# A change to a kernel

A Trainium2 kernel in Tile. Each change is traced through the code before it is run; then its result is given, and at the end why.

## The inputs

From the reference program:

~~~python
D_MODEL = 1024
BATCH = 1
SEQ = 1024
DEPTH = 1
HG_EXPAND = 128
HG_HEADS = D_MODEL // HG_EXPAND
HG_DK = HG_EXPAND
HG_DV = D_MODEL // HG_HEADS
HG_QK = HG_HEADS * HG_DK
HG_WIDTH = HG_HEADS * HG_DV
HG_CHUNK = 64
RET_HEADS = D_MODEL // 256
RET_DK = D_MODEL // RET_HEADS
RET_DV = 2 * RET_DK
RET_QK = RET_HEADS * RET_DK
RET_WIDTH = RET_HEADS * RET_DV
RET_CHUNK = 128
ROPE_BASE = 10000.0
D_FF = 4 * D_MODEL
DEEPNORM_ALPHA = (2 * DEPTH) ** 0.25
DEEPNORM_BETA = (8 * DEPTH) ** -0.25
LN_EPS = 1e-5
HEAD_NORM_EPS = 1e-6
ADA_SCALE = 0.1
IN_SIZES = (HG_QK, HG_QK, HG_WIDTH, HG_WIDTH,
            RET_QK, RET_QK, RET_WIDTH, RET_WIDTH,
            D_MODEL, D_MODEL)
IN_WIDTH = sum(IN_SIZES)
kernel_name = "hgrn2_retention_gated_hybrid_deepnorm_adaln"
_drawn_inputs = setup_inputs
def setup_inputs(seed: int = 0) -> dict:
    key = jax.random.key(seed)
    ks = jax.random.split(key, 20)
    f32 = jnp.float32
    def nrm(k, shape, scale):
        return jax.random.normal(k, shape, f32) * scale
    x = nrm(ks[0], (BATCH, SEQ, D_MODEL), 1.0)
    c = nrm(ks[1], (BATCH, D_MODEL), 1.0)
    positions = jnp.broadcast_to(jnp.arange(SEQ, dtype=jnp.int32), (BATCH, SEQ))
    lb_logits = nrm(ks[2], (DEPTH, HG_QK), 0.5)
    w_ada = nrm(ks[3], (DEPTH, D_MODEL, 6 * D_MODEL), ADA_SCALE * D_MODEL ** -0.5)
    b_ada = nrm(ks[4], (DEPTH, 6 * D_MODEL), 0.01)
    w_in = nrm(ks[5], (DEPTH, D_MODEL, IN_WIDTH), D_MODEL ** -0.5)
    w_pa = nrm(ks[6], (DEPTH, HG_WIDTH, D_MODEL), HG_WIDTH ** -0.5)
    w_pb = nrm(ks[7], (DEPTH, RET_WIDTH, D_MODEL), RET_WIDTH ** -0.5)
    w_o = nrm(ks[8], (DEPTH, D_MODEL, D_MODEL), DEEPNORM_BETA * D_MODEL ** -0.5)
    ln1_g = 1.0 + nrm(ks[9], (DEPTH, D_MODEL), 0.02)
    ln1_b = nrm(ks[10], (DEPTH, D_MODEL), 0.02)
    w_up = nrm(ks[11], (DEPTH, D_MODEL, D_FF), D_MODEL ** -0.5)
    b_up = nrm(ks[12], (DEPTH, D_FF), 0.02)
    w_down = nrm(ks[13], (DEPTH, D_FF, D_MODEL), DEEPNORM_BETA * D_FF ** -0.5)
    b_down = nrm(ks[14], (DEPTH, D_MODEL), 0.02)
    ln2_g = 1.0 + nrm(ks[15], (DEPTH, D_MODEL), 0.02)
    ln2_b = nrm(ks[16], (DEPTH, D_MODEL), 0.02)
    return {"x": x, "c": c, "positions": positions, "lb_logits": lb_logits,
            "w_ada": w_ada, "b_ada": b_ada, "w_in": w_in, "w_pa": w_pa, "w_pb": w_pb,
            "w_o": w_o, "ln1_g": ln1_g, "ln1_b": ln1_b, "w_up": w_up, "b_up": b_up,
            "w_down": w_down, "b_down": b_down, "ln2_g": ln2_g, "ln2_b": ln2_b}
def setup_inputs(seed=0):
    import zlib
    import numpy as np
    out = dict(_drawn_inputs(seed))
    spreads = {}
    factors = {'b_ada': 4.632,
     'ln1_g': 2.721,
     'ln1_b': 2.771,
     'b_up': 4.681,
     'b_down': 18.06,
     'ln2_g': 8.215,
     'ln2_b': 8.181}
    for name, (base, spread) in spreads.items():
        noise = np.random.default_rng([zlib.crc32(name.encode()), seed]).standard_normal(out[name].shape)
        drawn = base * np.exp(spread * noise) if base else spread * noise
        out[name] = __import__('jax').numpy.asarray(drawn.astype(out[name].dtype))
    for name, factor in factors.items():
        out[name] = (out[name] * factor).astype(out[name].dtype)
    return out
~~~

## The kernel

This version passes the check below. Parts that the changes do not touch are left out, as marked.

~~~python
import math
from contextlib import ExitStack
from itertools import chain, islice
import numpy as np
import concourse.bass as bass
import concourse.tile as tile
from concourse import mybir
F32 = mybir.dt.float32
F32R = mybir.dt.float32r
I32 = mybir.dt.int32
U8 = mybir.dt.uint8
AF = mybir.ActivationFunctionType
# ... lines 13 to 15 left out
P = 128
# ... lines 17 to 19 left out
HH = 8
RH = 4
# ... lines 22 to 26 left out
C_HQ, C_HF, C_HI, C_HG = 0, 1024, 2048, 3072
# ... lines 28 to 30 left out
N_ROWS = 112
S_SHIFT1, S_SCALE1, S_GATE1, S_SHIFT2, S_SCALE2, S_GATE2 = range(6)
K_ID, K_CAUSAL, K_THETA, K_VSC, K_OSC = 0, 128, 256, 257, 289
N_CONST = 321
DOWN_TAIL = 8
# ... lines 36 to 46 stand in the diff
    c = np.zeros((P, N_CONST), np.float32)
    c[:, K_ID:K_ID + P] = np.eye(P, dtype=np.float32)
    j = np.arange(P)[:, None]
    i = np.arange(P)[None, :]
    c[:, K_CAUSAL:K_CAUSAL + P] = (i >= j).astype(np.float32)
# ... lines 52 to 54 left out
    lg = np.log1p(-np.exp2(np.float32(-5.0) - np.arange(RH, dtype=np.float32))).astype(np.float32)
    for h in range(RH):
# ... lines 57 to 64 left out
    for n, s in enumerate(H_SIZES):
        half, quad = j // s % 4, j // (4 * s) == r // (2 * s)
        for i, f in enumerate((r // s % 2 * 2, 1, 0)):
            o = P + 64 + 384 * n + 128 * i
            m[:, o:o + 64] = m[:, o + 64:o + 128] = (half == f) & quad
    return c, m
def weave(a, b, na, nb):
    da = db = False
    ia = ib = 0
    while not (da and db):
        if not da and (db or ia * nb <= ib * na):
            ia += 1
            da = next(a, a) is a
        elif not db:
            ib += 1
            db = next(b, b) is b
def mix(*parts):
    order = sorted((a + (b - a) * (i + 0.5) / n, j) for j, (g, n, a, b) in enumerate(parts) for i in range(n))
    for _, j in order:
        next(parts[j][0], None)
def drain(g):
    for _ in g:
        pass
LINE = 256
class Pool:
    def __init__(self, pool):
        self.pool = pool
    def tile(self, shape, dtype=F32, **kw):
        n, size = math.prod(shape[1:]), 1 if dtype == U8 else 4
        full = -(-n * size // LINE) * LINE // size
        if full == n:
            return self.pool.tile(list(shape), dtype, **kw)
        t = self.pool.tile([shape[0], full], dtype, **kw)[:, :n]
        return t if len(shape) == 2 else t.rearrange("p (a b) -> p a b", a=shape[1])
class Trunk:
# ... lines 100 to 115 stand in the diff
    def pool(self, name, side=None, stack=None, **kw):
        p = (stack or self.ctx).enter_context(self.tc.tile_pool(name=name, bufs=1, side=side, **kw))
        return p if kw else Pool(p)
    def ps(self, tag, shape=(P, 512)):
        bufs = {"d": 3, "a": 2, "b": 1, "c": 2}[tag]
        t = self.psum.tile([P, 512], F32, tag="ps_" + tag, bufs=bufs, name=self.uid("ps" + tag))
        return t[:shape[0], :shape[1]]
    def e2(self, dt=F32):
        return self.xp.tile([P, 512], dt, tag="e", bufs=N_SMALL, name=self.uid("e"))
    def e4(self, dt=F32):
        return self.xp.tile([P, T], dt, tag="fk", bufs=4, name=self.uid("fk"))
    def ut(self, dt=F32R, k=4):
        t = self.up.tile([P, 2048], dt, tag="U", bufs=N_LARGE, name=self.uid("U"))
        return t.rearrange("p (k t) -> p k t", k=k)
    def ublk(self, k, half):
        hi, lo = self.cb[("B11", "B12", "B21", "B22")[2 * (k // 4) + half]]
        return hi[:, k % 4], lo[:, k % 4]
    def split(self, hi, lo, src):
        self.nc.scalar.activation(hi, src, AF.Copy)
        self.nc.vector.tensor_tensor(lo, src, hi.bitcast(F32), op=ALU.subtract)
# ... lines 136 to 142 left out
    def spec_T(self, w, r0, c0, key, place=("w", "w")):
        tiles = []
        for t in (0, 1):
            ops = []
            for i in (0, 1):
                src = (lambda a, t=t: a[:, :, t * P:(t + 1) * P])
                ops.append(((lambda d, i=i: d.rearrange("p (k c) -> p k c", k=8)[:, 4 * i:4 * i + 4, :]), i, src))
# ... lines 150 to 153 left out
    def in_turn(self, a, b):
        (pa, ta), (pb, tb) = a, b
        tb = [(key, place, [(d, i + len(pa), s) for d, i, s in ops]) for key, place, ops in tb]
        return pa + pb, [ta[0], tb[0], ta[1], tb[1]]
    def specs_S(self, groups):
        V = self.nc.vector
# ... lines 160 to 188 left out
        V = self.nc.vector
# ... lines 190 to 303 left out
    def dense_T(self, wh, wl, half, rhs=None, tag="d"):
        rhs = rhs or self.ublk
        pd = self.ps(tag)
# ... lines 307 to 317 left out
        V = self.nc.vector
# ... lines 319 to 340 left out
    def et(self):
        return self.ev.tile([P, 512], F32, tag="e", bufs=self.e_bufs, name=self.uid("e"))
# ... lines 343 to 346 left out
    def seven(self, groups):
        V = self.nc.vector
        Z = self.ps("c")
        self.product(Z, groups[0][0], "A12", "B21", True)
        for g, (key, use) in enumerate(groups):
# ... lines 352 to 355 left out
            X = self.ps("d")
# ... lines 357 to 359 left out
            Y = self.ps("a")
# ... lines 361 to 376 left out
    def seven_rows(self, groups):
        V = self.nc.vector
# ... lines 379 to 394 left out
        for g, (key, use) in enumerate(groups):
            x1 = [self.keep(b) for b in Z]
            X = four("dddb")
# ... lines 398 to 400 left out
            Y = Z
# ... lines 402 to 421 left out
    def use_rows(self, dst, silu):
        def use(m, half, tt, src, bank):
            n = 4 * half + tt
            t = src
            if silu:
                t = self.et()
                self.nc.scalar.activation(t, src, AF.Sigmoid)
                self.nc.vector.tensor_tensor(t, t, src, op=ALU.mult)
            elif bank:
                t = self.keep(src)
            self.nc.gpsimd.dma_start(dst[m][n * P:n * P + P, :], t)
        return use
    def consts(self):
# ... lines 435 to 456 left out
        sg = self.small[:, 24:32]
        nc.scalar.activation(sg, c, AF.Sigmoid)
        self.cond = self.small[:, 32:40]
        nc.vector.tensor_tensor(self.cond, c, sg, op=ALU.mult)
# ... lines 461 to 480 left out
        self.lb = self.small[:, 56:64]
        nc.vector.tensor_tensor(self.lb, e, e, op=ALU.subtract)
        self.omlb = self.small[:, 64:72]
# ... lines 484 to 496 left out
    def start(self):
# ... lines 498 to 539 left out
        def turn(k, hf):
# ... lines 541 to 546 left out
            nc.scalar.activation(u, pt, AF.Identity,
                                 scale=self.mod[:, S_SCALE1 * 8 + k:S_SCALE1 * 8 + k + 1],
                                 bias=self.mod[:, S_SHIFT1 * 8 + k:S_SHIFT1 * 8 + k + 1])
# ... lines 550 to 556 left out
        banks = [[self.ps("d"), self.ps("d")], [self.ps("d"), self.ps("a")], [self.ps("a"), self.ps("b")]]
        ada(1)
        done = 1
        for k in range(KT):
# ... lines 561 to 563 left out
            for hf in (0, 1):
# ... lines 565 to 568 left out
                for (wh, wl), bk in zip(wt, banks):
                    self.mm3(bk[hf], wh[:, k], wl[:, k], *self.ublk(k, hf), k == 0, False)
            if k >= 4 and k < 7:
                next(combos)
        for j, ((wh, wl), bk) in enumerate(zip(wt, banks)):
# ... lines 574 to 579 left out
        return banks, combos
    def start_end(self, banks, combos):
        nc = self.nc
        nc.gpsimd.dma_start(self.mask8, self.i["k_mask"])
        for m in range(4):
            if m == 3:
                wh, wl = self.W(("gb", 1, 1))
                banks.append([])
            for hf in (0, 1):
                if m == 3:
                    banks[3].append(self.dense_T(wh, wl, hf))
                sg = self.wp.tile([P, 512], F32, tag="gate", bufs=2, name=self.uid("gate"))
                nc.scalar.activation(sg, banks[m][hf], AF.Sigmoid)
                nc.gpsimd.dma_start(self.gb_d[m][:, hf * 512:hf * 512 + 512], sg)
        drain(combos)
    def use_gate(self, dst, silu):
        def use(m, half, src, bank):
            nc = self.nc
            t = self.et()
            nc.scalar.activation(t, src, AF.Sigmoid)
            if silu:
# ... lines 601 to 606 stand in the diff
            if m == 0:
                kept[half] = src
                return
            V = self.nc.vector
            sl = slice(half * 512, half * 512 + 512)
            pe, po = kept[half], src
            cos, sin = self.cos[:, sl], self.sin[:, sl]
            t = [self.et() for _ in range(3)]
            V.tensor_tensor(t[0], pe, cos, op=ALU.mult)
            V.tensor_tensor(t[1], pe, sin, op=ALU.mult)
            V.tensor_tensor(t[2], po, sin, op=ALU.mult)
            V.tensor_tensor(t[0], t[0], t[2], op=ALU.subtract)
            V.tensor_tensor(pe, po, cos, op=ALU.mult)
            V.tensor_tensor(t[1], t[1], pe, op=ALU.add)
            for e in (0, 1):
                self.nc.gpsimd.dma_start(dst[e * P:(e + 1) * P, sl], t[e])
        return use
    def reload(self):
        t = self.ut(F32)
        self.nc.sync.dma_start(t.rearrange("p k t -> p (k t)"), self.b12_d)
        yield from self.combine("B12", t)
    def h_dense(self, p):
        self.hst[p] = [dict(), dict()]
        self.h_values(p)
        for hd in (0, 1):
            for what in ("hq", "hf"):
# ... lines 633 to 640 stand in the diff
        s = self.hst[p][hd]
        wh, wl = self.W((what, p, hd))
        if what == "hq":
            s["q"] = self.hq[hd]
        elif what == "hf":
            s["f"], s["k"] = self.e4(), self.e4()
        for hf in (0, 1):
            sl = slice(hf * 512, hf * 512 + 512)
            pd = self.dense_T(wh, wl, hf)
            if what == "hf":
                nc.scalar.activation(s["f"][:, sl], pd, AF.Sigmoid)
                nc.scalar.activation(s["k"][:, sl], pd, AF.Sigmoid, scale=-1.0)
                nc.scalar.activation(s["f"][:, sl], s["f"][:, sl], AF.Identity,
                                     scale=self.omlb[:, h:h + 1], bias=self.lb[:, h:h + 1])
            else:
                sg = self.e2()
                nc.scalar.activation(sg, pd, AF.Sigmoid)
                pr, sr = (a.rearrange("p (b two) -> p two b", two=2) for a in (pd, sg))
                nc.vector.scalar_tensor_tensor(s["q"][:, 0:2, hf * 256:hf * 256 + 256], pr, self.omlb[:, h:h + 1], sr,
                                               op0=ALU.mult, op1=ALU.mult)
            yield
    def h_values(self, p):
        v = self.hv[p % 2]
        self.hst[p][0]["v"] = self.hst[p][1]["v"] = v
        c0 = p % 2 * 256
        self.nc.sync.dma_start(v, self.hi_d[p // 2][:, c0:c0 + 256].rearrange("(t p) c -> p t c", p=P))
    def h_rec(self, p, hd):
        nc = self.nc
        h = 2 * p + hd
        s = self.hst[p][hd]
        q, f, k, v = s["q"], s["f"], s["k"], s["v"]
        S = [self.hS[(2 * h + hf) % len(self.hS)] for hf in (0, 1)]
        V = nc.vector
        fv = f.rearrange("p (b two) -> p two b", two=2)
# ... lines 675 to 687 left out
        X = self.hX
# ... lines 689 to 695 left out
        for ln, sz in enumerate(H_SIZES):
            B = T // (4 * sz)
# ... lines 698 to 709 left out
            for bk in range(4):
# ... lines 711 to 726 left out
                for j, (dst, src) in enumerate(((Sv[:, :, 1::2], pv[:, :, 0, 0::2]), (Sv[:, :, 2:4], pv[:, :, :, 1]),
                                                (Sv[:, :, 2:4], pv[:, :, 1, 0::2]))):
                    o = P + 64 + 384 * ln + 128 * j
                    V.copy_predicated(dst, self.mask8[:, o:o + 128].rearrange("p (b two s) -> p b two s", two=2, s=sz), src)
# ... lines 731 to 739 left out
        for hf in (0, 1):
            g = self.e2()
            nc.sync.dma_start(g, self.hg_d[h][:, hf * 512:hf * 512 + 512])
            pb = self.ps("b")
            for c in range(4):
                cs = slice(hf * 512 + c * P, hf * 512 + c * P + P)
                nc.tensor.transpose(pb[:, c * P:(c + 1) * P], k[:, cs], self.ident)
            kt = self.e2()
            nc.scalar.activation(kt, pb, AF.Copy)
            ob, sq = (self.e2().rearrange("p (c e) -> p c e", c=4) for _ in (0, 1))
            ms = self.xp.tile([P, 4], F32, tag="ms", bufs=2, name=self.uid("ms"))
            for c in range(4):
                n = 4 * hf + c
                cs = slice(n * P, n * P + P)
                vn = v[:, n, hd * P:(hd + 1) * P]
# ... lines 755 to 758 left out
                nc.scalar.activation(ob[:, c, :], po, AF.Copy)
                nc.scalar.activation(sq[:, c, :], ob[:, c, :], AF.Square, accum_out=ms[:, c:c + 1])
                if n < 7:
# ... lines 762 to 765 left out
                        nc.vector.tensor_copy(ns, pu)
                    else:
                        nc.vector.scalar_tensor_tensor(ns, state, Dt[:, n:n + 1], pu, op0=ALU.mult, op1=ALU.add)
                    state = ns
                yield
# ... lines 771 to 784 stand in the diff
        for c in range(4):
            r = nc.tensor.transpose(pb[:, c * P:(c + 1) * P], ob[:, c, :], self.ident)
            if c == 0:
                self.tc.keep_in_program_order(r)
# ... lines 789 to 801 stand in the diff
        for m in ms:
            wh, wl = self.W((what, m // 2, m % 2))
            for hf in (0, 1):
                pd = self.dense_T(wh, wl, hf)
                sg = self.e2()
                nc.scalar.activation(sg, pd, AF.Sigmoid)
                nc.gpsimd.dma_start(dst[m][:, hf * 512:hf * 512 + 512], sg)
                yield
    def h_merge(self):
        nc = self.nc
        o = []
        for e in range(KT):
            t = self.wr.tile([P, 1024], F32, tag="raw", bufs=4, name=self.uid("ohr"))
            nc.sync.dma_start(t, self.oh_d[e])
            o.append(self.ut(k=2))
            self.split(o[e][:, 0], o[e][:, 1], t)
        yield
        rhs = lambda k, half: (o[k][:, 0, half * 512:half * 512 + 512], o[k][:, 1, half * 512:half * 512 + 512])
        for m in range(KT):
            wh, wl = self.W(("pa", m // 2, m % 2))
            for hf in (0, 1):
                sl = slice(hf * 512, hf * 512 + 512)
                sg = self.e2()
                nc.sync.dma_start(sg, self.ga_d[m][:, sl])
                pd = self.dense_T(wh, wl, hf, rhs)
                nc.vector.tensor_tensor(sg, pd, sg, op=ALU.mult)
                nc.gpsimd.dma_start(self.y1_d[m][:, sl], sg)
# ... lines 829 to 831 left out
        V = nc.vector
# ... lines 833 to 878 left out
    def r_qk(self, h):
        nc, V = self.nc, self.nc.vector
# ... lines 881 to 883 left out
        for hf in (0, 1):
            sl = slice(hf * 512, hf * 512 + 512)
# ... lines 886 to 895 left out
            for cp in (0, 1):
                pb = self.ps("a")
                for c in (0, 1):
                    for e in (0, 1):
                        cc = 2 * cp + c
                        nc.tensor.transpose(pb[:, c * 256 + e * P:c * 256 + (e + 1) * P], k[e][:, cc * P:(cc + 1) * P], self.ident)
                n = 2 * hf + cp
                self.split(nh[:, n], nl[:, n], pb)
# ... lines 904 to 906 left out
    def r_scores(self, h, q, k):
# ... lines 908 to 910 left out
        for c in range(4):
            cs = slice(c * P, (c + 1) * P)
# ... lines 913 to 917 left out
        sf = self.e2().rearrange("p (c i) -> p c i", c=4)
        nc.vector.tensor_tensor(sf, pa.rearrange("p (c i) -> p c i", c=4),
                                self.cst[:, K_CAUSAL:K_CAUSAL + P].unsqueeze(1).to_broadcast([P, 4, P]), op=ALU.mult)
        sh, sl = (self.e2(F32R).rearrange("p (c i) -> p c i", c=4) for _ in (0, 1))
        self.split(sh, sl, sf)
        self.rst[h].setdefault("s", []).append((sh, sl))
    def behind(self, a, b):
        self.tc.add_manual_dep(a.ins, b.ins.name, mybir.DependencyInfo(mybir.DependencyClass.NoSync, mybir.DependencyReason.DATA),
                               reason="accumulation groups of one bank in turn")
    def r_v(self, h, n):
        nc = self.nc
        hi, lo = self.e2(F32R), self.e2(F32R)
        t = lo.bitcast(F32)
        nc.sync.dma_start(t, self.v_d[h][n * P:n * P + P, :])
        sc = self.cst[:, K_VSC + h * 8 + n:K_VSC + h * 8 + n + 1]
# ... lines 933 to 943 stand in the diff
        of = [a[:, n] for a in (self.ut(F32), self.ut(F32)) for n in range(4)]
        G = [self.ps(banks[0]), self.ps(banks[1])]
        gs = None
        for n in range(8):
            g = self.e2()
            nc.sync.dma_start(g, self.rg_d[h][n * P:n * P + P, :])
            if n < 7:
                v.append(self.r_v(h, n + 1))
            vh, vl = v[n]
            hf, c = n // 4, n % 4
            cs = slice(c * P, (c + 1) * P)
            ns = None
# ... lines 956 to 967 stand in the diff
            sh, sl = st["s"][hf]
            pairs = [(sh[:, c, :], vh), (sl[:, c, :], vh), (sh[:, c, :], vl)]
            if n > 0:
                for e in (0, 1):
                    qh, ql = st["q"][hf][e]
                    gh, gl = gs[e]
                    pairs += [(qh[:, cs], gh), (ql[:, cs], gh), (qh[:, cs], gl)]
            for i, (l, r) in enumerate(pairs):
                mm(po, l, r, start=i == 0, stop=i == len(pairs) - 1)
# ... lines 977 to 993 stand in the diff
        b6, mv, rs = stat[:, 0:6], stat[:, 8:10], stat[:, 12:13]
        V.bn_stats(b6, of)
        V.bn_aggr(mv, b6)
        V.tensor_scalar(rs, mv[:, 1:2], HEAD_EPS, None, op0=ALU.add)
# ... lines 998 to 1004 stand in the diff
        for e in range(4):
            nc.tensor.transpose(pb[:, e * P:(e + 1) * P], of[:, e * P:(e + 1) * P], self.ident)
        ot = self.e2().rearrange("p (e t) -> p e t", e=4)
        nc.scalar.activation(ot, pb.rearrange("p (e t) -> p e t", e=4), AF.Copy)
        nc.gpsimd.dma_start(self.or_d[h].rearrange("(e p) t -> p e t", p=P)[:, :, n * P:(n + 1) * P], ot)
    def ada_sum(self, sec, g):
        raws = self.W(("ada", sec, g), ahead=4)
        acc = self.e2()[:, :256] if self.ap is None else self.ap.tile([P, 256], F32, tag="adacc", bufs=4, name=self.uid("acc"))
# ... lines 1013 to 1015 left out
    def ada_sums(self):
        pr = None
        for n, (acc, sec, g) in enumerate(self.acc):
            if n % 2 == 0:
                pr = self.ps("a")
            pn = pr[:, n % 2 * 256:n % 2 * 256 + 256]
# ... lines 1022 to 1026 left out
    def ada_row(self, acc, sec, g, pr):
        nc = self.nc
        nc.tensor.matmul(pr, self.ones, acc, start=True, stop=True)
        br = (self.et() if self.ap else self.e2())[:1, :256]
        nc.sync.dma_start(br, self.i["b_ada"][0:1, sec * D + 256 * g:sec * D + 256 * g + 256])
        nc.vector.scalar_tensor_tensor(br, pr, 1.0, br, op0=ALU.add, op1=ALU.add)
        nc.gpsimd.dma_start(self.g_d[sec][0:1, 256 * g:256 * g + 256], br)
    def r_merge_in(self, h, e):
        t = self.wr.tile([P, T], F32, tag="raw", bufs=4, name=self.uid("onr"))
        self.nc.sync.dma_start(t, self.or_d[h][e * P:(e + 1) * P, :])
        o = self.ut(k=2)
        self.split(o[:, 0], o[:, 1], t)
        return o[:, 0], o[:, 1]
    def r_merge_acc(self, h, mp, os, halves, key, ahead):
        nc, V = self.nc, self.nc.vector
        wh, wl = self.W(key, k=4, ahead=ahead)
        for j in (0, 1):
            m = 2 * mp + j
            ms = slice(j * P, (j + 1) * P)
            for hf in halves:
                sl = slice(hf * 512, hf * 512 + 512)
                if h == RH - 1:
                    gb = self.e2()
# ... lines 1050 to 1062 stand in the diff
                V.tensor_tensor(ya, ya, pd, op=ALU.add)
# ... lines 1064 to 1073 stand in the diff
        return t
    def norm_stats(self, stat):
        nc, V = self.nc, self.nc.vector
        mv, rs = stat[:, 16:18], stat[:, 20:21]
        V.bn_aggr(mv, stat[:, 0:12].rearrange("p (c s) -> p c s", c=2))
        V.tensor_scalar(rs, mv[:, 1:2], LN_EPS, None, op0=ALU.add)
        nc.gpsimd.tensor_tensor(rs, rs, self.mhalf[:, :1], op=ALU.pow)
        return mv, rs
    def out_proj(self):
        nc, V, i = self.nc, self.nc.vector, self.i
# ... lines 1084 to 1092 left out
        def coefs():
            AB = op.tile([P, 16], F32, name="u2AB")
            A, B = AB[:, 0:8], AB[:, 8:16]
            V.tensor_tensor(A, self.cols[:, B_G1:B_G1 + 8], s2, op=ALU.mult)
            V.tensor_tensor(B, self.cols[:, B_B1:B_B1 + 8], s2, op=ALU.mult)
            V.tensor_tensor(B, B, h2, op=ALU.add)
# ... lines 1099 to 1101 left out
            for j in range(2):
                js = slice(j * 512, j * 512 + 512)
# ... lines 1104 to 1108 left out
                V.scalar_tensor_tensor(RB[:, js], RB[:, js], ALPHA, t0, op0=ALU.mult, op1=ALU.add)
            return A, B, RA, RB
        def y_parts(t):
            yh = self.wp.tile([P, 8, P], F32R, tag="wh", bufs=3, name=self.uid("yh"))
            yl = self.wp.tile([P, 8, P], F32R, tag="wl", bufs=3, name=self.uid("yl"))
            for q in (0, 1):
                ks = slice(4 * q, 4 * q + 4)
                self.split(yh[:, ks], yl[:, ks], self.y[t // 4][q][:, :, t % 4 * P:t % 4 * P + P])
            return yh, yl
        ys = y_parts(0)
        for t in range(8):
            yh, yl = ys
            if t < 7:
                ys = y_parts(t + 1)
# ... lines 1123 to 1125 left out
            for ch in (0, 1):
                cs = slice(ch * 512, ch * 512 + 512)
# ... lines 1128 to 1131 left out
                V.scalar_tensor_tensor(z[:, cs], xt[:, cs], ALPHA, z[:, cs], op0=ALU.mult, op1=ALU.add)
                V.bn_stats(stat[:, 6 * ch:6 * ch + 6], z[:, cs])
            mv, rs = self.norm_stats(stat)
            nm = stat[:, 24:25]
            V.scalar_tensor_tensor(nm, mv[:, 0:1], -1.0, rs, op0=ALU.mult, op1=ALU.mult)
# ... lines 1137 to 1149 stand in the diff
        hf, tl = t // 4, t % 4
        ts = slice(tl * P, (tl + 1) * P)
        if tl == 0:
            for q in (0, 1):
                self.u2f[f"B{q + 1}{hf + 1}"] = self.ut(F32)
        for q in (0, 1):
            pt = self.ps("a")
            for k in range(4):
                nc.tensor.transpose(pt[:, k * P:(k + 1) * P], z[:, (4 * q + k) * P:(4 * q + k + 1) * P], self.ident)
            for k in range(4):
                kk = 4 * q + k
                nc.scalar.activation(self.u2f[f"B{q + 1}{hf + 1}"][:, k, ts], pt[:, k * P:(k + 1) * P], AF.Identity,
                                     scale=A[:, kk:kk + 1], bias=B[:, kk:kk + 1])
        zp = self.op.tile([P, D], F32, tag="zp", bufs=1, name=self.uid("zp"))
        V.tensor_tensor(zp, z, RA, op=ALU.mult)
        V.tensor_tensor(zp, zp, RB, op=ALU.add)
        nc.gpsimd.dma_start(self.z2_d[t], zp)
        if t == 3:
            self.u2 = self.second_parts(0)
        elif t > 3:
            next(self.u2, None)
    def second_parts(self, hf):
        for q in (0, 1):
            b = f"B{q + 1}{hf + 1}"
            yield from self.combine(b, self.u2f[b])
    def keep_h(self, j, name, t):
        self.nc.gpsimd.dma_start(self.h_d[j][name], t)
    def use_square(self, j, tile, last):
        V = self.nc.vector
        h = {}
        def use(m, half, src, bank):
            nc = self.nc
            i = 2 * j + m
            t = tile() if bank else src
            nc.scalar.activation(t, src, AF.Relu, bias=self.cols[:, B_UP + i:B_UP + i + 1])
            nc.scalar.activation(t, t, AF.Square)
            h[(half, m)] = t
            name = f"L{half + 1}{m + 1}"
            if name != "L21":
                self.keep_h(j, name, t)
            if name == "L21":
                h["S3"] = tile()
                V.tensor_tensor(h["S3"], h[(0, 0)], t, op=ALU.subtract)
                self.keep_h(j, "S3", h["S3"])
            elif name == "L22":
                s1, s2 = h[(1, 0)], tile()
                V.tensor_tensor(s1, s1, t, op=ALU.add)
                self.keep_h(j, "S1", s1)
                V.tensor_tensor(s2, s1, h[(0, 0)], op=ALU.subtract)
                self.keep_h(j, "S2", s2)
                h["S2"] = s2
            if (m, half) == last:
                s4 = tile()
                V.tensor_tensor(s4, h[(0, 1)], h["S2"], op=ALU.subtract)
                self.keep_h(j, "S4", s4)
# ... lines 1205 to 1207 left out
    def up_plain(self):
        wt = [self.W(("up", 0, t)) for t in (0, 1)]
        use = self.use_square(0, self.rt, (1, 1))
        for half in (0, 1):
            for m in (0, 1):
                use(m, half, self.dense_T(*wt[m], half), True)
    def down_seven(self):
        nc, V, i = self.nc, self.nc.vector, self.i
        fp = self.fp
        banks = {"Y": [self.ps(c) for c in "aacc"], "X": [self.ps(c) for c in "dddb"]}
# ... lines 1218 to 1231 left out
        def prepare(n):
# ... lines 1233 to 1240 left out
            if right == "R21":
                src = r[0][:, 1]
            elif right == "R11":
                src = r[0][:, 0]
            elif right == "T1":
                src = self.t1 = tmp()
                V.tensor_tensor(src, r[0][:, 512:], r[0][:, :512], op=ALU.subtract)
            elif right == "T2":
                src = T2[j]
                V.tensor_tensor(src, r[1], self.t1, op=ALU.subtract)
            elif right == "R22":
                src = r[0][:, 512:]
                V.tensor_tensor(T2[j], r[0][:, :512], T2[j], op=ALU.subtract)
            elif right == "T3":
                src = tmp()
                V.tensor_tensor(src, r[0][:, 1], r[0][:, 0], op=ALU.subtract)
            else:
                src = T2[j]
# ... lines 1259 to 1262 left out
        def multiply(n, tts, last):
            s, j, p = seq[n]
            bank, first = stages[s][p][2:]
# ... lines 1266 to 1274 left out
        def first_part(t, cs, bank=None):
# ... lines 1276 to 1281 left out
        def second_part(t):
            mv, rs = self.norm_stats(stats[:, t])
# ... lines 1284 to 1286 left out
                V.scalar_tensor_tensor(z, z, rs, consts["lb"][:, cs], op0=ALU.mult, op1=ALU.add)
# ... lines 1288 to 1290 left out
        def add(bank, t, cs):
# ... lines 1292 to 1297 left out
        later = []
        for n, (s, j, p) in enumerate(seq):
# ... lines 1300 to 1304 left out
            if later:
                later.pop(0)()
            if s == 4 and j >= J - DOWN_TAIL:
                if j == J - 1:
                    for tt in range(4):
                        for m in range(n - DOWN_TAIL + 1, n + 1):
                            multiply(m, (tt,), True)
                        first_part(4 + tt, lo, banks["X"][tt])
# ... lines 1313 to 1317 left out
            for tt in range(4):
                X, Y = banks["X"][tt], banks["Y"][tt]
                if (s, p) == (0, 0):
                    keep(Y, tt, lo)
                elif (s, p) == (0, 1):
                    add(X, tt, lo)
                    later.append(lambda tt=tt: first_part(tt, lo))
# ... lines 1325 to 1328 left out
                elif s == 2:
                    add(X, 4 + tt, up)
                    later.append(lambda tt=tt: first_part(4 + tt, up))
                elif s == 3:
                    add(Y, tt, up)
                    later.append(lambda tt=tt: first_part(tt, up))
            if s == 3:
                later += [lambda tt=tt: second_part(tt) for tt in range(4)]
def build(ctx, tc, ins, out):
# ... lines 1338 to 1341 left out
    k.wr = k.pool("raw", "left")
    k.psum = k.pool("psum", space=PSUM)
    k.dp = k.pool("dram", space=DRAM)
    dt = lambda name, n, rows=P: [k.dp.tile([rows, T], F32, name=f"{name}{j}") for j in range(n)]
    k.oh_d, k.hg_d = dt("oh_d", HH), dt("hg_d", HH)
# ... lines 1347 to 1357 stand in the diff
    w_in = ins["w_in"]
    light = []
    for j in range(4):
        light.append((("hg", j), C_HG + 256 * j, k.use_gate(lambda m, j=j: k.hg_d[2 * j + m], True)))
        light.append((("ga", j), C_GA + 256 * j, k.use_gate(lambda m, j=j: k.ga_d[2 * j + m], False)))
    kept = light[:3]
    del light[:3]
    for h in range(RH):
        kept.append((("rq", h), C_RQ + 256 * h, k.use_turned(k.rq_d[h])))
# ... lines 1367 to 1376 stand in the diff
        c0 = s * D + 256 * g
# ... lines 1378 to 1391 stand in the diff
                    plain.append(k.spec_1(ins["w_o"][kk * P:(kk + 1) * P, :], ("wo", kk), "R" if kk == 6 else "w" if kk == 7 else "U"))
    plain.append(k.spec_T(ins["w_up"], 0, 0, ("up", 0)))
    ups = [(("up", j), k.use_square(j, k.rt, (1, 0))) for j in range(1, 16)]
    rest = k.specs_S([(ins["w_up"], 256 * key[1], key, False) for key, _ in ups])
    wd = ins["w_down"]
    two = lambda j, cs: wd[256 * j:256 * j + 256, cs].rearrange("(k p) c -> p k c", p=P)
    lo, up = slice(0, 512), slice(512, 1024)
    for st in range(4):
        for j in range(FT // 2):
            pcs = {0: [two(j, lo)],
                   1: [wd[256 * j:256 * j + P, :], wd[256 * j + P:256 * j + 256, up]],
                   2: [two(j, up)],
# ... lines 1404 to 1408 left out
    sevens = k.specs_R([(w_in, {"hi": C_HI, "rv": C_RV, "rg": C_RG}[key[0]] + 1024 * key[1], key) for key, _ in rows],
                       [(ADA_AT[j], spec) for j, spec in enumerate(ada)])
    sevens += k.specs_S([(w_in, c0, key, key[0] in ("rq", "rk")) for key, c0, _ in kept])
    k.build_stream([first, sevens, plain, rest], {("gb", 2, 0): 1})
    with ExitStack() as sb:
        with ExitStack() as sx:
            k.wp = k.pool("w0", "left", sx)
            with ExitStack() as s:
                k.st = k.pool("start", "right", s)
                begun = k.start()
            k.sp = k.pool("s", "right", sb)
            k.w_phase = 1
            k.start_end(*begun)
        with ExitStack() as se:
# ... lines 1423 to 1428 left out
            with ExitStack() as sa:
                k.ap = k.pool("ada", "left", sa)
                for n, _ in enumerate(k.seven_rows(rows)):
                    if n in ROT_AT:
                        next(turns)
            weave(k.seven([(key, use) for key, _, use in kept]), turns, 12, 2)
    k.hst, k.rst = {}, {}
# ... lines 1436 to 1438 left out
    with ExitStack() as s:
        k.xp = k.pool("x", "right", s)
        k.ap = None
        drain(k.reload())
        weave(k.gate_proj("gb", k.gb_d, range(4, KT)), k.r_head(0), 8, 12)
        X = k.ut(F32)
        k.hS = [X[:, j].rearrange("p (c i) -> p c i", c=4) for j in range(4)]
        for t in k.hS:
            tc.nc.gpsimd.memset(t, 0.0)
        k.hX = k.ut(F32, 2)
        hq = [k.up.tile([P, 2048], F32, tag="U", bufs=N_LARGE, name=f"hq{j}") for j in (0, 1)]
        k.hq = [t[:, :1536].rearrange("p (w b) -> p w b", w=3) for t in hq]
        k.hD = [t[:, 1536:] for t in hq]
# ... lines 1452 to 1474 stand in the diff
                    final = hv == (1,) and mp == 3
# ... lines 1476 to 1482 stand in the diff
                        k.wo.append(k.W(("wo", 4 * hv[0] + mp), k=1, ahead=0 if final else 2))
    if True:
        k.u2f = {}
        with ExitStack() as s:
            k.op = k.pool("op", "right", s)
            k.out_proj()
    with ExitStack() as sh:
# ... lines 1490 to 1492 left out
        drain(k.second_parts(1))
        k.up_plain()
        parts = k.combos(k.u2f, k.tp)
        for _ in range(4):
            next(parts)
        sw.close()
        k.hp = k.pool("hparts", "left")
        with ExitStack() as se:
# ... lines 1501 to 1503 left out
            next(body)
            for _ in range(3):
                next(parts)
            next(body)
            drain(parts)
            drain(body)
# ... lines 1510 to 1513 left out
def kernel(**inputs):
    import concourse.bacc as bacc
    from concourse.bass_utils import run_bass_kernel_spmd
# ... lines 1517 to 1536 left out
~~~

## The check

Each version is built for the chip and then run in the instruction-level simulator with its race detector on. The run must end, and the outputs must be finite and agree with the reference within bounds. A version can fail by a data race, a semaphore race, a deadlock, NaN or inf, wrong values, a read of memory that it has not written, or a refusal by the build. The simulator fills memory that was never written with NaN and refuses most reads of bytes that still belong to an earlier tile. Tile gives a tile its slot at its first write; tiles of one tag take their slots in the order in which the code first writes them, while other ready work may be reordered; a deadlock over slots is found when the kernel is built. The race detector takes semaphore waits and drains, with what follows from them, as order. Queue order serves between TensorE's matmuls and transposes, except in the row-tile case below; on another engine it does not order a compute instruction's write after an earlier compute instruction's read, whatever the distance. It also counts as data races, when nothing orders them, two engines on one PSUM bank and 32-partition quadrant, reads included; two matmuls from different row tiles of one tiling mode into one bank and quadrant; and two Pool instructions in which different Q7 cores both read or both write the same 16 partitions, the cores being counted from each operand's start partition. A wait on an engine's compute instruction covers its earlier compute instructions. Most reads of SBUF or PSUM bytes last written under another tensor's name are refused, padding included.

## Change 1, to the kernel above

~~~diff
--- before.py
+++ after.py
@@ -36,11 +36,13 @@
 N_LARGE = 14
 H_SIZES = (2, 8, 32)
 N_MASK = P + 64 + 3 * 384
-ADA_WITH = (1, 2)
+ADA_WITH = {2: (0, 1, 2, 3)}
 ADA_AT = (3, 5, 7, 9, 20, 22, 24, 26, 40, 43, 58, 61)
 ROT_AT = (13, 17, 21)
 N_SMALL = 15
-PB_END, R1_N, R1_AT = 36, 5, 20
+H7 = 2
+REC_0, H_LOAD = 42, 6
+MIX = (44, 78, 116)
 ADA_ORDER = [(s, g) for s in (S_GATE2, S_GATE1, S_SCALE2, S_SHIFT2) for g in range(4)]
 H_DEFER = (6, 8)
 def constants():
@@ -100,16 +102,17 @@
     def __init__(self, ctx, tc, ins, out):
         self.ctx, self.tc, self.nc, self.i, self.out = ctx, tc, tc.nc, ins, out
         self.n = 0
-        self.pend = []
+        self.pend = {"h": [], "r": [], "z": []}
         self.acc = []
         self.cb = {}
-    def later(self, steps, fn):
-        self.pend.append([steps, fn])
-    def tick(self, flush=False):
-        for p in self.pend:
+    def later(self, q, steps, fn):
+        self.pend[q].append([steps, fn])
+    def tick(self, q, flush=False):
+        pend = self.pend[q]
+        for p in pend:
             p[0] -= 1
-        while self.pend and (flush or self.pend[0][0] <= 0):
-            self.pend.pop(0)[1]()
+        while pend and (flush or pend[0][0] <= 0):
+            pend.pop(0)[1]()
     def uid(self, s):
         self.n += 1
         return f"{s}_{self.n}"
@@ -601,6 +604,29 @@
                 nc.vector.tensor_tensor(t, t, src, op=ALU.mult)
             nc.gpsimd.dma_start(dst(m)[:, half * 512:half * 512 + 512], t)
         return use
+    def use_query(self, p):
+        def use(m, half, src, bank):
+            nc = self.nc
+            h = 2 * p + m
+            sg, t = self.et(), self.et()
+            nc.scalar.activation(sg, src, AF.Sigmoid)
+            pr, sr = (a.rearrange("p (b two) -> p two b", two=2) for a in (src, sg))
+            tv = t.rearrange("p (two b) -> p two b", two=2)
+            nc.vector.scalar_tensor_tensor(tv, pr, self.omlb[:, h:h + 1], sr, op0=ALU.mult, op1=ALU.mult)
+            nc.gpsimd.dma_start(self.q_d[h].rearrange("p (w b) -> p w b", w=2)[:, :, half * 256:half * 256 + 256], tv)
+        return use
+    def use_forget(self, p):
+        def use(m, half, src, bank):
+            nc = self.nc
+            h = 2 * p + m
+            sl = slice(half * 512, half * 512 + 512)
+            f, t = self.et(), self.et()
+            nc.scalar.activation(f, src, AF.Sigmoid)
+            nc.scalar.activation(t, src, AF.Sigmoid, scale=-1.0)
+            nc.scalar.activation(f, f, AF.Identity, scale=self.omlb[:, h:h + 1], bias=self.lb[:, h:h + 1])
+            nc.gpsimd.dma_start(self.f_d[h][:, sl], f)
+            nc.gpsimd.dma_start(self.k_d[h][:, sl], t)
+        return use
     def use_turned(self, dst):
         kept = {}
         def use(m, half, src, bank):
@@ -633,8 +659,19 @@
                 yield from self.h_cols(p, what, hd)
     def h_fill(self, begun):
         yield from begun
-        for p in range(1, 4):
+        for p in range(1, H7):
             yield from self.h_dense(p)
+    def h_load(self, p, hd):
+        nc = self.nc
+        if hd == 0:
+            self.hst[p] = [dict(), dict()]
+            self.h_values(p)
+        h = 2 * p + hd
+        s = self.hst[p][hd]
+        s["q"], s["f"], s["k"] = self.hq[hd], self.e4(), self.e4()
+        nc.sync.dma_start(s["q"][:, 0:2], self.q_d[h].rearrange("p (w b) -> p w b", w=2))
+        nc.sync.dma_start(s["f"], self.f_d[h])
+        nc.sync.dma_start(s["k"], self.k_d[h])
     def h_cols(self, p, what, hd):
         nc = self.nc
         h = 2 * p + hd
@@ -771,14 +808,14 @@
             nc.vector.tensor_scalar(ms, ms, 1.0 / P, HEAD_EPS, op0=ALU.mult, op1=ALU.add)
             rs = self.xp.tile([P, 4], F32, tag="rs", bufs=2, name=self.uid("rs"))
             nc.gpsimd.tensor_tensor(rs, ms, self.mhalf[:, :4], op=ALU.pow)
-            self.later(2, lambda ob=ob, rs=rs, hf=hf, g=g: self.h_scale(p, h, hf, ob, rs, g))
+            self.later("h", 2, lambda ob=ob, rs=rs, hf=hf, g=g: self.h_scale(p, h, hf, ob, rs, g))
             yield
     def h_scale(self, p, h, hf, ob, rs, g):
         for c in range(4):
             r = self.nc.scalar.activation(ob[:, c, :], ob[:, c, :], AF.Copy, scale=rs[:, c:c + 1])
             if c == 0:
                 self.tc.keep_in_program_order(r)
-        self.later(H_DEFER[p // 3] - 2, lambda: self.h_out(h, hf, ob, g))
+        self.later("h", H_DEFER[p // 3] - 2, lambda: self.h_out(h, hf, ob, g))
     def h_out(self, h, hf, ob, g):
         nc = self.nc
         pb = self.ps("b")
@@ -789,13 +826,16 @@
         ot = self.e2()
         nc.vector.tensor_tensor(ot, pb, g, op=ALU.mult)
         nc.gpsimd.dma_start(self.oh_d[h][:, hf * 512:hf * 512 + 512], ot)
-    def h_pair_rec(self, p, heads=(0, 1)):
-        for hd in heads:
-            for _ in self.h_rec(p, hd):
-                self.tick()
+    def h_pair_rec(self, p):
+        for hd in (0, 1):
+            for n, _ in enumerate(self.h_rec(p, hd)):
+                self.tick("h")
+                h = 2 * p + hd + 1
+                if n == H_LOAD and 2 * H7 <= h < HH:
+                    self.h_load(h // 2, h % 2)
                 yield
-        while heads[-1] == 1 and p == 3 and self.pend:
-            self.tick()
+        while p == 3 and self.pend["h"]:
+            self.tick("h")
             yield
     def gate_proj(self, what, dst, ms):
         nc = self.nc
@@ -933,11 +973,11 @@
         nc.scalar.activation(hi, t, AF.Copy, scale=sc)
         nc.vector.scalar_tensor_tensor(lo, t, sc, hi.bitcast(F32), op0=ALU.mult, op1=ALU.subtract)
         return hi, lo
-    def r_head(self, h, banks="ccb"):
+    def r_head(self, h, banks="ccb", large=False):
         nc, V = self.nc, self.nc.vector
         v = [self.r_v(h, 0)]
         for _ in self.r_qk(h):
-            self.tick()
+            self.tick("r")
             yield
         st = self.rst[h]
         mm = nc.tensor.matmul
@@ -956,12 +996,16 @@
             if n < 7:
                 kh, kl = st["kn"][n // 2]
                 ns = []
+                gu = self.ut() if large else None
                 for e in (0, 1):
                     es = slice(e * P, (e + 1) * P)
                     for i, (l, r) in enumerate(((kh, vh), (kl, vh), (kh, vl))):
                         mm(G[e], l[:, n % 2, es], r, start=n == 0 and i == 0, stop=i == 2, skip_group_check=n > 0)
-                    gg = self.e4(F32R)
-                    gh, gl = gg[:, :512], gg[:, 512:]
+                    if large:
+                        gh, gl = gu[:, 2 * e], gu[:, 2 * e + 1]
+                    else:
+                        gg = self.e4(F32R)
+                        gh, gl = gg[:, :512], gg[:, 512:]
                     self.split(gh, gl, G[e])
                     ns.append((gh, gl))
             po = self.ps(banks[2])
@@ -977,17 +1021,17 @@
             gs = ns
             nc.scalar.activation(of[n], po, AF.Copy, scale=self.cst[:, K_OSC + h * 8 + n:K_OSC + h * 8 + n + 1])
             self.r_norm(h, n, of[n], g)
-            self.tick()
+            self.tick("r")
             yield
     def r_heads(self):
         for h in range(2, RH):
             yield from self.r_head(h)
-        while self.pend:
-            self.tick()
+        while self.pend["r"]:
+            self.tick("r")
             yield
     def r_fill(self):
         yield from self.h_merge()
-        self.os = [self.r_merge_in(1, e) for e in range(4)]
+        self.os = [self.r_merge_in(2, e) for e in range(4)]
     def r_norm(self, h, n, of, g):
         nc, V = self.nc, self.nc.vector
         stat = self.xp.tile([P, 16], F32, tag="stat", bufs=2, name=self.uid("stat"))
@@ -998,7 +1042,7 @@
         nc.gpsimd.tensor_tensor(rs, rs, self.mhalf[:, :1], op=ALU.pow)
         V.scalar_tensor_tensor(of, of, mv[:, 0:1], g, op0=ALU.subtract, op1=ALU.mult)
         nc.scalar.activation(of, of, AF.Copy, scale=rs)
-        self.later(3, lambda: self.r_out(h, n, of))
+        self.later("r", 3, lambda: self.r_out(h, n, of))
     def r_out(self, h, n, of):
         nc = self.nc
         pb = self.ps("a")
@@ -1050,13 +1094,20 @@
                     nc.sync.dma_start(gb, self.gb_d[m][:, sl])
                     y1 = self.e2()
                     nc.sync.dma_start(y1, self.y1_d[m][:, sl])
+                ys = slice(m % 4 * 512, m % 4 * 512 + 512)
+                if h == 1:
+                    t = self.e2()
+                    nc.sync.dma_start(t, self.yb_d[0][hf][m // 4][:, ys])
                 pd = self.ps("d")
                 for e in range(4):
                     self.mm3(pd, wh[:, e, ms], wl[:, e, ms], os[e][0][:, sl], os[e][1][:, sl], e == 0, e == 3)
-                if h == 0:
-                    t = self.e2()
-                    nc.scalar.activation(t, pd, AF.Copy)
-                    nc.gpsimd.dma_start(self.yb_d[hf][m // 4][:, m % 4 * 512:m % 4 * 512 + 512], t)
+                if h < 2:
+                    if h == 0:
+                        t = self.e2()
+                        nc.scalar.activation(t, pd, AF.Copy)
+                    else:
+                        V.tensor_tensor(t, t, pd, op=ALU.add)
+                    nc.gpsimd.dma_start(self.yb_d[h][hf][m // 4][:, ys], t)
                     yield
                     continue
                 ya = self.y[hf][m // 4][:, m % 4]
@@ -1064,10 +1115,10 @@
                 if h == RH - 1:
                     V.tensor_tensor(ya, ya, gb, op=ALU.mult)
                     nc.gpsimd.tensor_tensor(ya, ya, y1, op=ALU.add)
-    def r_first(self):
-        os = [self.r_merge_in(0, e) for e in range(4)]
+    def r_first(self, h):
+        os = [self.r_merge_in(h, e) for e in range(4)]
         for mp in range(4):
-            yield from self.r_merge_acc(0, mp, os, (0, 1), ("pb", 0, mp, 0), 2)
+            yield from self.r_merge_acc(h, mp, os, (0, 1), ("pb", h, mp, 0), 2)
     def row(self, pool, ap, tag):
         t = pool.tile([P, D], F32, tag=tag, bufs=1, name=self.uid(tag))
         self.nc.sync.dma_start(t, ap.to_broadcast([P, D]))
@@ -1137,13 +1188,13 @@
             nc.scalar.activation(z, z, AF.Identity, scale=rs, bias=nm)
             if t < 6:
                 x_rows(t + 2)
-            self.tick()
+            self.tick("z")
             if t == 0:
                 cf = coefs()
-            self.later(1, lambda t=t, z=z: self.out_second(t, z, *cf))
+            self.later("z", 1, lambda t=t, z=z: self.out_second(t, z, *cf))
             if t == 6:
                 self._split_to(self.w_next + 1)
-        self.tick(True)
+        self.tick("z", True)
         drain(self.u2)
     def out_second(self, t, z, A, B, RA, RB):
         nc, V = self.nc, self.nc.vector
@@ -1347,11 +1398,12 @@
     k.v_d, k.rg_d = ([k.dp.tile([T, 512], F32, name=f"{c}_d{h}") for h in range(RH)] for c in ("v", "rg"))
     k.hi_d = [k.dp.tile([T, 512], F32, name=f"hi_d{h}") for h in (0, 1)]
     k.or_d = dt("or_d", RH, 512)
+    k.q_d, k.f_d, k.k_d = dt("q_d", HH), dt("f_d", HH), dt("k_d", HH)
     k.rq_d, k.rk_d = dt("rq_d", RH, 256), dt("rk_d", RH, 256)
     k.ga_d, k.gb_d, k.y1_d = dt("ga_d", KT), dt("gb_d", KT), dt("y1_d", KT)
     k.h_d = [{c: k.dp.tile([P, 512], F32, name=f"h_d{j}{c}") for c in ("L11", "L12", "L22", "S1", "S2", "S3", "S4")}
              for j in range(FT // 2)]
-    k.yb_d = [[k.dp.tile([P, 2048], F32, name=f"yb_d{a}{b}") for b in (0, 1)] for a in (0, 1)]
+    k.yb_d = [[[k.dp.tile([P, 2048], F32, name=f"yb_d{h}{a}{b}") for b in (0, 1)] for a in (0, 1)] for h in (0, 1)]
     k.b12_d = k.dp.tile([P, 2048], F32, name="b12_d")
     k.z2_d = [k.dp.tile([P, D], F32, name=f"z2_d{t}") for t in range(8)]
     k.g_d = {s: k.dp.tile([1, D], F32, name=f"g_d{s}") for s in (S_GATE1, S_GATE2)}
@@ -1367,10 +1419,13 @@
         if h < RH - 1:
             kept.append(light.pop(0))
         kept.append((("rk", h), C_RK + 256 * h, k.use_turned(k.rk_d[h])))
+    for p in range(H7, 4):
+        kept.append((("hq", p), C_HQ + 256 * p, k.use_query(p)))
+        kept.append((("hf", p), C_HF + 256 * p, k.use_forget(p)))
     kept += light
     first = [k.spec_T(w_in, 0, C_GB + 256 * m, ("gb", m)) for m in (0, 1)]
     plain = [k.spec_T(w_in, 0, C_GB + 256 * m, ("gb", m), ("U" if m == 2 else "w", "w")) for m in (2, 3)]
-    for p in range(4):
+    for p in range(H7):
         plain.append(k.in_turn(*(k.spec_T(w_in, 0, c0 + 256 * p, (c, p)) for c, c0 in (("hq", C_HQ), ("hf", C_HF)))))
     ada = []
     for s, g in ADA_ORDER:
@@ -1378,14 +1433,14 @@
         pcs = [ins["w_ada"][512 * i:512 * i + 512, c0:c0 + 256].rearrange("(k p) c -> p k c", p=P) for i in (0, 1)]
         ada.append((pcs, [(("ada", s, g), "raw", None)]))
     for h in range(RH):
-        if h == 1:
+        if h == 2:
             for m in range(4):
                 plain.append(k.spec_T(ins["w_pa"], 0, 256 * m, ("pa", m)))
         for hv in (0, 1) if h == RH - 1 else (0,):
             for mp in range(4):
                 w = ins["w_pb"][512 * h:512 * h + 512, 256 * mp:256 * mp + 256].rearrange("(k p) c -> p k c", p=P)
                 plain.append(k.spec_1(w, ("pb", h, mp, hv)))
-                if h in ADA_WITH and mp % 2 == 1:
+                if mp in ADA_WITH.get(h, ()):
                     plain.append(ada.pop())
                 if h == RH - 1:
                     kk = 4 * hv + mp
@@ -1452,23 +1507,24 @@
         k.hv = [k.ut(F32, 8) for _ in (0, 1)]
         begun = k.h_dense(0)
         for _ in range(6):
-            k.tick()
             next(begun)
         rec = (x for p in range(4) for x in k.h_pair_rec(p))
-        weave(k.h_fill(begun), islice(rec, 123), 26, 123)
-        pb, r1 = k.r_first(), k.r_head(1)
-        for _ in range(2):
-            next(pb)
-        mix((rec, 31, 0, 31), (pb, 14, 0, PB_END), (r1, R1_N, R1_AT, 36))
+        weave(k.h_fill(begun), islice(rec, REC_0), 10, REC_0)
+        pb0, r1, pb1 = k.r_first(0), k.r_head(1, "ddd", True), k.r_first(1)
+        n = 154 - REC_0
+        mix((rec, n, 0, n), (pb0, 16, 0, MIX[0]), (r1, 4, MIX[0] - 8, MIX[0]), (r1, 8, MIX[0], MIX[1]), (pb1, 16, MIX[1], MIX[2]))
         drain(rec)
-        drain(pb)
-        weave(k.r_fill(), chain(r1, k.r_heads()), 17, 34)
+        drain(r1)
+        while k.pend["r"]:
+            k.tick("r")
+        drain(pb1)
+        weave(k.r_fill(), k.r_heads(), 17, 27)
         k.wo = []
         k.y = [[k.ut(F32) for _ in (0, 1)] for _ in (0, 1)]
         for a in (0, 1):
             for b in (0, 1):
-                tc.nc.sync.dma_start(k.y[a][b].rearrange("p k t -> p (k t)"), k.yb_d[a][b])
-        for h in range(1, RH):
+                tc.nc.sync.dma_start(k.y[a][b].rearrange("p k t -> p (k t)"), k.yb_d[1][a][b])
+        for h in range(2, RH):
             os, k.os = k.os, []
             for hv in ((0,), (1,)) if h == RH - 1 else ((0, 1),):
                 for mp in range(4):
@@ -1476,7 +1532,7 @@
                     drain(k.r_merge_acc(h, mp, os, hv, ("pb", h, mp, hv[0]), 0 if final else 2))
                     if h < RH - 1:
                         k.os.append(k.r_merge_in(h + 1, mp))
-                    if h in ADA_WITH and mp % 2 == 1:
+                    if mp in ADA_WITH.get(h, ()):
                         k.ada_sum(*k.w_tiles[k.w_next][1][1:])
                         k.ada_sums()
                     if h == RH - 1:
~~~

### Trace

1. The diff, hunk by hunk.
- Constants: `ADA_WITH` becomes a dict, and `H7`, `REC_0`, `H_LOAD`, `MIX` are new.
- `Trunk`: `pend` splits into queues "h", "r", "z", and `later` and `tick` take a queue.
- `use_query`, `use_forget`: new consumers, tag "e" tiles, writing DRAM `q_d`, `f_d`, `k_d`.
- `h_fill` stops at pair 1. `h_load` fills `hq`, two "fk" tiles and `hv`.
- `h_rec`, `h_scale` use queue "h". `h_pair_rec` loses `heads` and gains the load.
- `r_head`: queue "r"; option `large` puts the state parts in tag "U" instead of "fk". `r_heads` and `r_fill` shift to heads 2 and 3.
- `r_norm`: `later("r", 3, ...)`, whose function writes `or_d`.
- `r_merge_acc`, `r_first`: heads 0 and 1 pass through `yb_d[0]` and `yb_d[1]`.
- `out_proj`: queue "z".
- `build`: new DRAM tiles, new stream order, a new `mix`, and the removal of `k.tick()` from the six-trip loop.

2. `use_query`. `src` [128,512] viewed as `p two b` is [128,2,256]; `tv` has the same shape. The destination `q_d[h]` viewed as w=2, b=512 and cut to `half*256` is [128,2,256]. `h_load` reads it as [128,2,512] into `s["q"][:, 0:2]`, the layout that `h_cols` writes. At most one tensor input is in PSUM, and the DMA of `use_query` issues from GpSimd out of SBUF. This closes.

3. `use_forget`. It has the same three activations as `h_cols`: f, then 1-f through `scale=-1.0`, then the affine one with `omlb` and `lb`. Both halves are written to `f_d[h]` and `k_d[h]` for h = 4..7, and `kept` holds both keys for p = 2, 3. The reads in `h_load` are of heads 4..7 only, because of `2 * H7 <= h < HH`. This closes.

4. `h_load` timing. At p=1, hd=1, n=6, h = 4, so `h_load(2, 0)` runs while head 3 uses `hq[1]` and `hv[1]`; it writes `hq[0]` and `hv[0]`. At p=2, hd=0, h = 5 and it writes `hq[1]`. At p=2, hd=1, h = 6 and `hv[1]` is rewritten after pair 1. At p=3, hd=0, h = 7. Slots of "fk": two for the running head and two for the next make 4, equal to `bufs=4`.

5. `weave(k.h_fill(begun), islice(rec, REC_0), 10, REC_0)`. `h_dense` yields 8 times per pair, and 6 trips are consumed, so 2 + 8 = 10 remain. The third trip, which rewrites `hq[0]` for head 2, comes once 2*42 <= 10*ib, at ib = 9; before, 2*123 <= 26*ib gave ib = 10. Does head 0 still read its `q` in between? The reading lines of `h_rec` are left out, so this stays unresolved and carries no weight.

6. The "r" queue after head 0. `weave(..., k.r_head(0), 8, 12)` drains `r_head(0)`. Its body ends with, for each n, `self.r_norm(...)`, `self.tick("r")`, `yield`. Each `r_norm` appends an entry with 3 steps.
- n=5: 3, ticked to 2; at n=6 to 1; at n=7 to 0, fired.
- n=6: ticked to 2 at n=6, to 1 at n=7. Not fired.
- n=7: ticked to 2. Not fired.
So `r_out(0, 6, of)` and `r_out(0, 7, of)` are still pending when the generator ends. `r_out` is the writer of `self.or_d[h]` in columns `n * P:(n + 1) * P`, here 768:1024.

7. Who ticks "r" next? Before the change, the loop `for _ in range(6): k.tick(); next(begun)` took both entries to zero, and `h_pair_rec` ticked the same list. Now the loop holds `next(begun)` only, and `h_pair_rec` calls `self.tick("h")`. The remaining callers of `tick("r")` are `r_head`, `r_heads` and the `while k.pend["r"]` loop placed after the mix. The first of these to run is `r1`.

8. Order inside `mix`, with n = 154 - 42 = 112. `pb0` is (16, 0, 44), so its first trip sits at 44*0.5/16 = 1.375. The first trip of `r1` sits at 36 + 8*0.5/4 = 37. The first `next(pb0)` runs `os = [self.r_merge_in(h, e) for e in range(4)]`. Each call issues `dma_start(t, self.or_d[h][e * P:(e + 1) * P, :])`, all 1024 columns of `or_d[0]`.

9. Can Tile still place the two writers before this read? Dependencies follow the order in which instructions are traced. The read is traced first, so the later `r_out` writes are held behind it as writes after a read. Nothing earlier writes those columns: `k.or_d = dt("or_d", RH, 512)` makes tiles named for this use alone, and only `r_out` stores to them. The four loads therefore take 256 unwritten columns per row on every schedule.

10. The same question for head 1. `r1` is advanced 4 + 8 = 12 trips, matching the 12 of the `r_head(0)` weave, with the eighth trip of its second span before 78. Entries n=6 and n=7 are left at 1 and 2 again. `pb1` starts at 78 + 38*0.5/16 = 79.2 and reads all of `or_d[1]`. The flush loop `while k.pend["r"]: k.tick("r")` stands after the mix, too late. This is the same fault a second time.

11. Heads 2 and 3. After the flush, `weave(k.r_fill(), k.r_heads(), 17, 27)` ends with `while self.pend["r"]`. `r_fill` reads `or_d[2]` after `h_merge`, when `r_heads` has passed head 2 and its n=6, n=7 entries fire on the first trips of head 3. This closes.

12. "U" slots. `hS`, `hX`, two `hq` and two `hv` make 6, and the four `os` of `pb0` make 10. For `r1` there are two `of` tiles and two live `gu`, since `gs` of trip n-1 is last read at trip n. The allocations of `r_qk` are left out. With `os` of `pb0` finished by 44, known use is 6 + 2 + 2 = 10 of 14; the rest cannot be formed from the printed lines.

13. `r_merge_acc`. For h == 1, `t` loads `yb_d[0][hf][m // 4][:, ys]`, stored by head 0 with the same slice, and the sum goes to `yb_d[1]`. The later fill of `k.y` reads `yb_d[1]`. Names and shapes agree.

14. Ada order. `ADA_WITH = {2: (0, 1, 2, 3)}` gives four entries; the old setting gave 2 heads times 2. Both `plain.append(ada.pop())` and the consumer use `ADA_WITH.get(h, ())`. In `out_proj`, queue "z" receives and flushes its own entries. These close.

15. Weighing. The `hq` timing of step 5 is only possible. The missing flush of steps 6 to 9 holds on every schedule and comes first: `r_merge_in(0, e)` loads columns 768:1024 of `or_d[0]` before any write. The simulator's fill there is NaN, so a report as NaN is the near alternative. The first event is the read of memory never written, and that is the forecast.

Verdict before the run: it reads memory that it has not written, or goes out of bounds (chance of passing: 4 in 100).

### Result

The version produced NaN or inf.

~~~text
NonfiniteError: or_d0_99 has 32768 nan elements, 25%
~~~

## Trying a fix

Steps 6 to 9 found this fault. The message names `or_d0_99`, head 0's `or_d`. One load in `r_merge_in` takes 128 x 1024 = 131072 elements, of which the missing columns 768:1024 are 128 x 256 = 32768, the reported 25%. Step 10 names the same slip for head 1.

~~~diff
--- before.py
+++ after.py
@@ -1117,4 +1117,6 @@
                     nc.gpsimd.tensor_tensor(ya, ya, y1, op=ALU.add)
     def r_first(self, h):
+        while self.pend["r"]:
+            self.tick("r")
         os = [self.r_merge_in(h, e) for e in range(4)]
         for mp in range(4):
@@ -1508,4 +1510,5 @@
         begun = k.h_dense(0)
         for _ in range(6):
+            k.tick("r")
             next(begun)
         rec = (x for p in range(4) for x in k.h_pair_rec(p))
~~~

Two of six ticks empty head 0's queue early, as before the change, so its `of` tiles do not stay in "U". Head 1's twelfth trip falls at 75.875 and `pb1` begins at 79.2, so the loop in `r_first` stores columns 768:1024 before the loads. It adds two "a" banks and two "e" tiles in turn, a small slot risk. The `hq` timing of step 5 and the unprinted allocations weigh more: a fault there may have been hidden. Chance of passing: 77 in 100.

The patched version passed the check.

The pass confirms that nothing else in the change was hiding behind this fault in the simulator; the patched version was not run on a chip. It cures both heads' loads and keeps the change's plan. "It adds two "a" banks and two "e" tiles" is false: both `r_out` calls already stood in the loop after the mix and now come earlier. No run tested either hunk alone.

## Why change 1 failed

A deferred store is emitted only when its queue is ticked, and a load traced before it cannot receive its data; both follow from `later`, `tick` and the order of tracing. Before the change one shared queue, ticked in the six-trip loop, protected head 0. Head 1 ran on into `r_heads` before `r_fill` read it. A chip would be harmed too: the loads would take leftover DRAM bytes into the head's product.

The trace in hindsight. Steps 6 to 9 decided it. Step 15 is false in "The first event is the read of memory never written" as the report: the check reported NaN, which the step gave only as the near alternative. Step 1 is false in "`r_heads` and `r_fill` shift to heads 2 and 3": the diff leaves `for h in range(2, RH)` in `r_heads` as it was, and only `r_fill` moves, from head 1 to head 2; nothing later rests on it. Step 10's second fault was not reached by the first run, and the patched version closes it in `r_first` before `pb1` loads. Steps 5 and 12 rested on left-out lines. The patched version leaves `REC_0` and the "U" use of `large` in place, and it passed, so the simulator found no fault in either.

To carry over. When a shared deferral queue is split into several, list for each queue the entries left when its producer generator ends, and check that each of those entries has been run before the first load of what it stores is traced.
